# A change to a kernel

A Trainium2 kernel in Tile for eight cores. Each change is traced through the code before it is run; then its result is given, and at the end why.

## The inputs

From the reference program:

~~~python
D_MODEL = 1024
BATCH = 1
SEQ = 1024
DEPTH = 1
D_CONV_A = D_MODEL
D_CONV_B = D_MODEL
K_SHORT = 3
K_CONF = 31
D_IN = 3 * D_CONV_A + 2 * D_CONV_B + 2 * D_MODEL
N_GROUPS = 4
EXPERTS_PER_GROUP = 8
N_EXPERTS = N_GROUPS * EXPERTS_PER_GROUP
TOP_K = 2
D_EXPERT = D_MODEL // 2
BLOCK_ROWS = 128
RMS_EPS = 1e-6
LN_EPS = 1e-5
kernel_name = "hybrid_shortconv_conformer_hmoe_block"
_drawn_inputs = setup_float32
def setup_float32(seed: int = 0) -> dict:
    key = jax.random.key(0)
    ks = jax.random.split(key, 24)
    D, L = D_MODEL, DEPTH
    def nrm(k, shape, scale):
        return jax.random.normal(k, shape, jnp.float32) * scale
    return {
        "x": nrm(ks[0], (BATCH, SEQ, D), 1.0),
        "c": nrm(ks[1], (BATCH, D), 1.0),
        "w_ada": nrm(ks[2], (L, D, 6 * D), 0.5 * D ** -0.5),
        "b_ada": nrm(ks[3], (L, 6 * D), 0.02),
        "g_norm1": 1.0 + nrm(ks[4], (L, D), 0.05),
        "w_in": nrm(ks[5], (L, D, D_IN), D ** -0.5),
        "conv_a": nrm(ks[6], (L, K_SHORT, D_CONV_A), K_SHORT ** -0.5),
        "w_a_out": nrm(ks[7], (L, D_CONV_A, D), D_CONV_A ** -0.5),
        "conv_b": nrm(ks[8], (L, K_CONF, D_CONV_B), K_CONF ** -0.5),
        "b_conv_b": nrm(ks[9], (L, D_CONV_B), 0.02),
        "ln_conv_g": 1.0 + nrm(ks[10], (L, D_CONV_B), 0.05),
        "ln_conv_b": nrm(ks[11], (L, D_CONV_B), 0.02),
        "w_b_out": nrm(ks[12], (L, D_CONV_B, D), D_CONV_B ** -0.5),
        "w_o": nrm(ks[13], (L, D, D), D ** -0.5),
        "g_norm2": 1.0 + nrm(ks[14], (L, D), 0.05),
        "w_router_g": nrm(ks[15], (L, D, N_GROUPS), D ** -0.5),
        "b_router_g": nrm(ks[16], (L, N_GROUPS), 0.01),
        "w_router_e": nrm(ks[17], (L, D, N_EXPERTS), D ** -0.5),
        "b_router_e": nrm(ks[18], (L, N_EXPERTS), 0.01),
        "w_gate": nrm(ks[19], (L, N_EXPERTS, D, D_EXPERT), D ** -0.5),
        "w_up": nrm(ks[20], (L, N_EXPERTS, D, D_EXPERT), D ** -0.5),
        "w_down": nrm(ks[21], (L, N_EXPERTS, D_EXPERT, D), D_EXPERT ** -0.5),
        "g_final": 1.0 + nrm(ks[22], (D,), 0.05),
    }
def setup_float32(seed=0):
    import zlib
    import numpy as np
    out = dict(_drawn_inputs(seed))
    spreads = {}
    factors = {'b_conv_b': 8.0,
     'ln_conv_g': 6.513,
     'ln_conv_b': 8.0,
     'g_norm2': 3.245,
     'b_router_g': 8.0,
     'b_router_e': 6.962}
    for name, (base, spread) in spreads.items():
        noise = np.random.default_rng([zlib.crc32(name.encode()), seed]).standard_normal(out[name].shape)
        drawn = base * np.exp(spread * noise) if base else spread * noise
        out[name] = __import__('jax').numpy.asarray(drawn.astype(out[name].dtype))
    for name, factor in factors.items():
        out[name] = (out[name] * factor).astype(out[name].dtype)
    return out
def setup_inputs():
    return {k: jnp.asarray(v).astype(jnp.bfloat16) for k, v in setup_float32(0).items()}
~~~

## The kernel

This version passes the check below. Parts that the changes do not touch are left out, as marked.

~~~python
from concourse import mybir
import concourse.bass as bass
from concourse import masks
from concourse.replica_groups import get_cc_xor_peer_info
BF = mybir.dt.bfloat16
F32 = mybir.dt.float32
F16 = mybir.dt.float16
U32 = mybir.dt.uint32
I32 = mybir.dt.int32
ALU = mybir.AluOpType
ACTF = mybir.ActivationFunctionType
RG = [list(range(8))]
ALL = ("core_a", "core_b", "hbm")
class Pinned:
    def __init__(self, tc, engine):
        self.tc, self.engine = tc, engine
    def __getattr__(self, name):
        call = getattr(self.engine, name)
        def pinned(*a, **k):
            ins = call(*a, **k)
            return ins if ins is None else self.tc.keep_in_program_order(ins)
        return pinned
def input_shard_spec():
    return {
        "conv_a": (None, None, ALL),
        "conv_b": (None, None, ALL),
        "b_conv_b": (None, ALL),
        "w_gate": (None, ALL, None, None),
        "w_up": (None, ALL, None, None),
        "w_down": (None, ALL, None, None),
    }
def kernel(tc, ins, outs):
    nc = tc.nc
    with nc.allow_non_contiguous_dma(reason="small vectors"):
        _body(tc, nc, ins, outs)
def _body(tc, nc, ins, outs):
    from contextlib import ExitStack
    es = ExitStack()
    with es:
        cst = es.enter_context(tc.tile_pool(name="cst", bufs=1))
        wp = es.enter_context(tc.tile_pool(name="wp", bufs=1))
        wk = es.enter_context(tc.tile_pool(name="wk", bufs=1))
        ps = es.enter_context(tc.tile_pool(name="ps", bufs=1, space=bass.MemoryType.PSUM))
        dr = es.enter_context(tc.tile_pool(name="dr", bufs=1, space=bass.MemoryType.DRAM))
        arena = wp.tile([128, 6, 8192], BF, name="arena")
        def big(slot, dt=BF):
            a = arena[:, slot, :]
            return a if dt == BF else a.bitcast(dt)
        def t2(name, shape, dt):
            return wk.tile(shape, dt, name=name, tag="t2", bufs=9)
        def t4(name, shape, dt=F32):
            return wk.tile(shape, dt, name=name, tag="t4", bufs=4)
        def t8(name, shape, dt):
            return wk.tile(shape, dt, name=name, tag="t8", bufs=3)
        def bank(dtype=F32):
            n = 512 if dtype == F32 else 1024
            return ps.tile([128, n], dtype, name="bank", tag="bank", bufs=8)
        V, A, T, G, Q = (Pinned(tc, e) for e in (nc.vector, nc.scalar, nc.tensor, nc.gpsimd, nc.sync))
        queue = []
        def dep(a, b):
            tc.add_manual_dep(a.ins, b.ins.name, mybir.DependencyInfo(mybir.DependencyClass.Sync, mybir.DependencyReason.DATA),
                              reason="pace")
        def bulk(out, in_, window=4, after=None):
            d = Q.dma_start(out=out, in_=in_)
            if after is not None:
                dep(d, after)
            if len(queue) >= window:
                dep(d, queue[-window])
            queue.append(d)
            return d
        ug = wk.tile([128, 1056], F16, name="ug")
        nc.vector.memset(ug[:], 0.0)
        def warm(n):
            p = bank()
            for _ in range(n):
                T.matmul(p[:], idb[:], ug[:, 0:512], start=True, stop=True)
        pid = nc.sync.partition_id()
        vecA = cst.tile([16, 128], BF, name="vecA")
        nc.scalar.dma_start(out=vecA[0:8, :], in_=ins["c"].rearrange("o (k p) -> (o k) p", p=128))
        nc.scalar.dma_start(out=vecA[8:16, :], in_=ins["g_norm1"].rearrange("o (k p) -> (o k) p", p=128))
        cb = cst.tile([8, 512], BF, name="cb")
        nc.vector.memset(cb[:], 0.0)
        cva = cst.tile([28, 128], BF, name="cva")
        nc.scalar.dma_start(out=cb[0:7, :].rearrange("g (s c) -> g s c", s=4), in_=ins["conv_b"][0, 0:28, :].rearrange("(g s) c -> g s c", s=4))
        nc.scalar.dma_start(out=cb[7:8, 0:384].rearrange("g (s c) -> g s c", s=3), in_=ins["conv_b"][0, 28:31, :].rearrange("(g s) c -> g s c", s=3))
        nc.scalar.dma_start(out=cva[0:3, :], in_=ins["conv_a"][0])
        nc.scalar.dma_start(out=cva[3:4, :], in_=ins["b_conv_b"][:])
        nc.gpsimd.dma_start(out=cva[4:12, :], in_=ins["ln_conv_g"].rearrange("o (k p) -> (o k) p", p=128))
        nc.gpsimd.dma_start(out=cva[12:20, :], in_=ins["ln_conv_b"].rearrange("o (k p) -> (o k) p", p=128))
        nc.gpsimd.dma_start(out=cva[20:28, :], in_=ins["g_norm2"].rearrange("o (k p) -> (o k) p", p=128))
        wada1 = t4("wada1", [128, 8, 256], BF)
        w_ada = ins["w_ada"][0].rearrange("(k p) f -> p k f", p=128)
        for q in range(2):
            bulk(wada1[:, 4 * q:4 * q + 4, :], w_ada[:, 4 * q:4 * q + 4, bass.ds(pid * 256, 256)])
        bada1 = cst.tile([2, 256], BF, name="bada1")
        nc.vector.memset(bada1[:], 0.0)
        nc.sync.dma_start(out=bada1[0:1, :], in_=ins["b_ada"][:, bass.ds(pid * 256, 256)])
        xr_t = big(0)
        xr = xr_t.rearrange("p (n d) -> p n d", n=8)
# ... lines 100 to 102 left out
        B_, C_, X_, U_, V_, GA_, GB_ = range(7)
# ... lines 104 to 106 left out
        def load_win(s):
            bulk(win[:, s, :, :], w_in[:, s, :, bass.ds(pid * 128, 128)])
        load_win(V_)
        load_win(U_)
# ... lines 111 to 114 left out
        for q in range(4):
            bulk(wada2[:, 2 * q:2 * q + 2, :], w_ada[:, 2 * q:2 * q + 2, bass.ds(pid * 512 + 2048, 512)])
        bada2 = cst.tile([1, 512], BF, name="bada2")
        nc.sync.dma_start(out=bada2[:], in_=ins["b_ada"][:, bass.ds(pid * 512 + 2048, 512)])
        load_win(GA_)
        load_win(GB_)
        id32 = cst.tile([128, 128], F32, name="id32")
        idb = cst.tile([128, 128], BF, name="idb")
        with tc.high_priority():
            masks.make_identity(nc, id32[:])
            nc.vector.tensor_copy(idb[:], id32[:])
        idh = cst.tile([8, 8], F16, name="idh")
        nc.vector.tensor_copy(idh[:], id32[0:8, 0:8])
        onesb = cst.tile([128, 128], BF, name="onesb")
        nc.vector.memset(onesb[:], 1.0)
        mhalf = cst.tile([128, 8], F32, name="mhalf")
        nc.vector.memset(mhalf[:], -0.5)
        ones1 = cst.tile([1, 2], BF, name="ones1")
        nc.vector.memset(ones1[:], 0.0)
        nc.vector.memset(ones1[:, 0:1], 1.0)
        dum = cst.tile([128, 2], F32, name="dum")
# ... lines 136 to 138 left out
        vTa = cst.tile([128, 16], F32, name="vTa")
        V.tensor_copy(vTa[:], pv[:, 0:16])
        g1T = vTa[:, 8:16]
        scf = cst.tile([128, 8], F32, name="scf")
        A.activation(scf[:], vTa[:, 0:8], ACTF.Silu)
        scb = cst.tile([128, 8, 2], F16, name="scb")
# ... lines 145 to 151 left out
        ss = cst.tile([128, 8], F32, name="ss")
        rst = cst.tile([128, 8], F32, name="rst")
        dgx = wk.tile([128, 8, 128], F16, name="dgx", tag="dgx")
        hT_t = big(2, F16)
        hT = hT_t.rearrange("p (k t) -> p k t", k=8)
        def square(n, eng):
            junk = t2("junk", [128, 1024], BF)
            if eng is A:
                A.activation(junk[:], xr[:, n, :], ACTF.Square, accum_out=ss[:, n:n + 1])
            else:
                V.scalar_tensor_tensor(junk[:], xr[:, n, :], 1.0, xr[:, n, :], ALU.mult, ALU.mult, accum_out=ss[:, n:n + 1])
        def rst_of(a, b):
            V.tensor_scalar(rst[:, a:b], ss[:, a:b], 1.0 / 1024, 1e-6, ALU.mult, ALU.add)
            G.tensor_tensor(rst[:, a:b], rst[:, a:b], mhalf[:, a:b], ALU.pow)
        def dg_of(m, eng):
            if eng is A:
                A.activation(dgx[:, m, :], id32[:], ACTF.Copy, scale=rst[:, m:m + 1])
            else:
                V.tensor_scalar(dgx[:, m, :], id32[:], rst[:, m:m + 1], None, ALU.mult)
        square(0, A)
        mod1 = cst.tile([2, 256], F32, name="mod1")
        V.tensor_copy(mod1[:], pm[0:2, 0:256])
        modr = cst.tile([16, 256], F32, name="modr")
        with tc.collective(replica_groups=RG, shared_outs=[modr[:]], sems=1) as cc:
            inc = cc.remote_dma_broadcast_einops(modr[:], mod1[:], remote_sem=cc.sems[0], repeat="R p f -> S (R p) f")
            square(1, V)
# ... lines 178 to 188 left out
        def xhat(hf, ns, ks, banks):
            for n in ns:
                for k, p in zip(ks, banks):
                    T.matmul(p[:, n * 128:(n + 1) * 128], xr[:, 4 * hf + n, k * 128:(k + 1) * 128], dgx[:, 4 * hf + n, :], start=True, stop=True)
        def modulate(hf, ks, banks):
            for k, p in zip(ks, banks):
                o = hT[:, k, hf * 512:(hf + 1) * 512]
                if k % 2 == 0:
                    V.tensor_scalar(o, p[:], A1[:, k:k + 1], modT[:, k:k + 1], ALU.mult, ALU.add)
                else:
                    A.activation(o, p[:], ACTF.Identity, bias=modT[:, k:k + 1], scale=A1[:, k:k + 1])
        first = [bank() for _ in range(6)]
        xhat(0, range(4), range(6), first)
# ... lines 202 to 204 left out
        mrow = cst.tile([128, 2, 8, 2], F32, name="mrow")
        V.tensor_copy(mrow[:].rearrange("p j r h -> p (j r h)"), pmT[:, 0:32])
        modT_ = cst.tile([128, 8, 2], F32, name="modT")
        V.tensor_tensor(modT_[:].rearrange("p r j -> p j r"), mrow[:, :, :, 0], mrow[:, :, :, 1], ALU.add)
        modT = modT_[:].rearrange("p r j -> p (r j)")
        A1 = cst.tile([128, 8], F32, name="A1")
# ... lines 211 to 219 left out
        xo = cst.tile([128, 1024], BF, name="xo")
# ... lines 221 to 224 left out
        for t, nm in ((wa, "w_a_out"), (wb, "w_b_out"), (wo, "w_o")):
            v = ins[nm][0].rearrange("(k p) f -> p k f", p=128)
            for q in range(4):
                bulk(t[:, 2 * q:2 * q + 2, :], v[:, 2 * q:2 * q + 2, :])
        bulk(xo[:], ins["x"][0][bass.ds(pid * 128, 128), :])
        g2b = cst.tile([128, 1024], BF, name="g2b")
        bulk(g2b[:], ins["g_norm2"][:].to_broadcast([128, 1024]))
        wr = cst.tile([128, 8, 36], BF, name="wr")
        bulk(wr[:, :, 0:4], ins["w_router_g"][0].rearrange("(k p) f -> p k f", p=128))
        bulk(wr[:, :, 4:36], ins["w_router_e"][0].rearrange("(k p) f -> p k f", p=128))
        rb = cst.tile([128, 36], BF, name="rb")
        bulk(rb[:, 0:4], ins["b_router_g"][:].to_broadcast([128, 4]))
        bulk(rb[:, 4:36], ins["b_router_e"][:].to_broadcast([128, 32]))
        triu = cst.tile([128, 128], BF, name="triu")
        nc.gpsimd.affine_select(out=triu[:], in_=onesb[:], pattern=[[1, 128]], base=0, channel_multiplier=-1,
                                compare_op=ALU.is_gt, fill=0.0)
        iof = cst.tile([128, 128], F32, name="iof")
        nc.gpsimd.iota(iof[:], pattern=[[1, 128]], base=0, channel_multiplier=0, allow_small_or_imprecise_dtypes=True)
        thr = cst.tile([128, 8], F32, name="thr")
        nc.gpsimd.iota(thr[:], pattern=[[128, 8]], base=0, channel_multiplier=0, allow_small_or_imprecise_dtypes=True)
        iob = cst.tile([128, 128], BF, name="iob")
        nc.gpsimd.tensor_copy(iob[:], iof[:])
        tok = cst.tile([128, 8, 4], F32, name="tok")
        nc.gpsimd.iota(tok[:], pattern=[[128, 8], [0, 4]], base=0, channel_multiplier=1, allow_small_or_imprecise_dtypes=True)
        row_of = cst.tile([128, 8, 4], F32, name="row_of")
        for q in range(4):
            nc.gpsimd.iota(row_of[32 * q:32 * q + 32], pattern=[[32, 8], [0, 4]], base=256 * q, channel_multiplier=1,
                           allow_small_or_imprecise_dtypes=True)
        same4 = cst.tile([128, 128], F32, name="same4")
        nc.gpsimd.memset(same4[:], 1.0)
        for sign, base in ((1, 0), (-1, 3)):
            v4 = same4[:].rearrange("p (j c) -> p j c", c=4)
            nc.gpsimd.affine_select(out=v4, in_=v4, pattern=[[-4 * sign, 32], [0, 4]], base=base, channel_multiplier=sign,
                                    compare_op=ALU.is_ge, fill=0.0)
        epsc = cst.tile([128, 1], F32, name="epsc")
        nc.vector.memset(epsc[:], 1e-6)
        dump = cst.tile([128, 1], F32, name="dump")
        nc.gpsimd.iota(dump[:], pattern=[[1, 1]], base=1024, channel_multiplier=1, allow_small_or_imprecise_dtypes=True)
        wrf = cst.tile([128, 8, 36], F32, name="wrf")
        wrh = cst.tile([128, 2, 8, 36], BF, name="wrh")
        vals = cst.tile([128, 8, 4, 3], F16, name="vals")
        nc.gpsimd.tensor_copy(vals[:, :, :, 0], tok[:])
        pc = bank(BF)
        for s in range(4):
            for i in range(4):
                nc.tensor.transpose(pc[32 * s:32 * s + 32, 8 * i:8 * i + 8], cb[:, s * 128 + 32 * i:s * 128 + 32 * i + 32],
                                    idb[0:8, 0:8], tile_position=(0, 32 * s))
        nc.tensor.transpose(pc[:, 32:60], cva[:], idb[0:28, 0:28])
        cvT = cst.tile([128, 60], F32, name="cvT")
        nc.vector.tensor_copy(cvT[:], pc[:, 0:60])
        lng, lnb, g2T = cvT[:, 36:44], cvT[:, 44:52], cvT[:, 52:60]
        mask = cst.tile([128, 32], F32, name="mask")
        nc.gpsimd.tensor_tensor(mask[:], id32[:, 0:32], id32[:, 32:64], ALU.add)
        nc.gpsimd.tensor_tensor(mask[:], mask[:], id32[:, 64:96], ALU.add)
        nc.gpsimd.tensor_tensor(mask[:], mask[:], id32[:, 96:128], ALU.add)
        nc.gpsimd.tensor_scalar(mask[:], mask[:], 0.5, None, ALU.mult)
        Wd = cst.tile([128, 32, 32], BF, name="Wd")
        nc.vector.tensor_tensor(Wd[:], mask[:].unsqueeze(1).to_broadcast([128, 32, 32]),
                                cvT[:, 0:32].unsqueeze(2).to_broadcast([128, 32, 32]), ALU.mult)
        diag = cst.tile([128, 3, 128], BF, name="diag")
        for j in range(3):
            nc.vector.tensor_scalar(diag[:, j, :], idb[:], cvT[:, 32 + j:33 + j], None, ALU.mult)
        def zhalf(s, h, eng=nc.tensor):
            p = bank()
            for k in range(8):
                eng.matmul(p[:], win[:, s, k, :], hT[:, k, h * 512:(h + 1) * 512], start=(k == 0), stop=(k == 7))
            return p
        sv = t4("sv", [128, 1024])
        ca = t2("ca", [128, 1024], F16)
        ba = t2("ba", [128, 1024], F16)
        pa = wk.tile([128, 1026], F16, name="pa")
        nc.vector.memset(pa[:], 0.0)
        snd1 = t4("snd1", [128, 8, 2, 128], F16)
        rcv1 = cst.tile([128, 8, 2, 128], F16, name="rcv1")
        def second_half():
            for q in range(2):
                ks = range(4 * q, 4 * q + 4)
                banks = [bank() for _ in ks]
                xhat(1, range(4), ks, banks)
                modulate(1, ks, banks)
        u4 = t8("u4", [128, 4, 1052], F16)
        for h in range(2):
            c = slice(h * 512, (h + 1) * 512)
            z = zhalf(V_, h)
            nc.scalar.activation(sv[:, c], z[:], ACTF.Tanh, scale=0.5)
            z = zhalf(U_, h)
            nc.vector.scalar_tensor_tensor(ug[:, 15 + h * 512:15 + (h + 1) * 512], sv[:, c], 1.0, z[:], ALU.add, ALU.mult)
            if h == 0:
                second_half()
            lo, hi = ((0, 524), (524, 1052))[h]
            for i in range(4):
                for s in range(4):
                    eng = nc.scalar.copy if s == 3 else nc.vector.tensor_copy
                    eng(u4[32 * s:32 * s + 32, i, lo:hi], ug[32 * i:32 * i + 32, lo + s:hi + s])
            z = zhalf(C_, h)
            nc.scalar.copy(ca[:, c], z[:])
            z = zhalf(X_, h)
            nc.vector.tensor_tensor(pa[:, 1 + h * 512:1 + (h + 1) * 512], z[:], ca[:, c], ALU.mult)
            z = zhalf(B_, h)
            nc.scalar.copy(ba[:, c], z[:])
        pm2 = bank()
        for k in range(8):
            nc.tensor.matmul(pm2[0:1, :], scb[:, k, 0:1], wada2[:, k, :], start=(k == 0), stop=(k == 7))
        mod2 = cst.tile([1, 512], F16, name="mod2")
        nc.vector.tensor_tensor(mod2[:], pm2[0:1, :], bada2[:], ALU.add)
        modr2 = cst.tile([8, 512], F16, name="modr2")
        with tc.collective(replica_groups=RG, shared_outs=[modr2[:]], sems=1) as cc:
            inc = cc.remote_dma_broadcast_einops(modr2[:], mod2[:], remote_sem=cc.sems[0], repeat="R p f -> S (R p) f")
            cc.wait_inc(cc.sems[0], inc, acquire=[modr2[:]])
# ... lines 334 to 346 left out
        def a2a(dst, src):
            d = dst[:].rearrange("p r a t -> p r (a t)")
            s = src[:].rearrange("p r a t -> p r (a t)")
            with tc.collective(replica_groups=RG, shared_outs=[dst[:]], sems=1) as cc:
                inc = cc.remote_dma_broadcast_einops(d, s, remote_sem=cc.sems[0], rearrange="R p S f -> S p R f")
                cc.wait_inc(cc.sems[0], inc, acquire=[dst[:]])
# ... lines 353 to 355 left out
        def gate(i, h):
            z = zhalf((GA_, GB_)[i], h, T)
            A.activation(snd2[:, 4 * h:4 * h + 4, i, :], z[:].rearrange("p (s t) -> p s t", s=4), ACTF.Tanh, scale=0.5)
# ... lines 359 to 365 left out
        sh2T = cst.tile([128, 32], F16, name="sh2T")
# ... lines 367 to 372 left out
        cr = cst.tile([128, 36], F32, name="cr")
# ... lines 374 to 379 left out
        st = cst.tile([128, 4], F32, name="st")
# ... lines 381 to 385 left out
        ones32 = cst.tile([128, 128], F32, name="ones32")
# ... lines 387 to 391 left out
        part = dr.tile([1152, 1024], BF, name="part")
        zer = wk.tile([128, 1024], BF, name="zer", tag="dgx")
        nc.vector.memset(zer[:], 0.0)
        gu = [None] * 4
        dn = [None] * 4
        def load_gu(e, half, after=None):
            if half == 0:
                t = big(e)
                gu[e] = [t[:, 4096 * i:4096 * (i + 1)].rearrange("p (k f) -> p k f", k=8) for i in range(2)]
            v = ins[("w_gate", "w_up")[half]][0, e].rearrange("(k p) f -> p k f", p=128)
            for q in range(4):
                bulk(gu[e][half][:, 2 * q:2 * q + 2, :], v[:, 2 * q:2 * q + 2, :], after=after if q == 0 else None)
        def load_dn(e, after=None):
            if e % 2 == 0:
                t = big(4 + e // 2)
                dn[e:e + 2] = [t[:, 4096 * i:4096 * (i + 1)].rearrange("p (k f) -> p k f", k=4) for i in range(2)]
            v = ins["w_down"][0, e].rearrange("(k p) f -> p k f", p=128)
            for r in range(4):
                bulk(dn[e][:, r:r + 1, :], v[:, r:r + 1, :], after=after if r == 0 else None)
# ... lines 411 to 419 left out
        ohs = cst.tile([8, 8, 128], F16, name="ohs")
# ... lines 421 to 423 left out
        A2 = cst.tile([128, 1024], F32, name="A2")
        def row(j):
            p = bank()
            T.matmul(p[:], ohs[:, j, :], modr2[:], start=True, stop=True)
            return p
        def row_copy(dst, j, scale=1.0):
            for h in range(2):
                A.activation(dst[:, h * 512:(h + 1) * 512], row(j + h)[:], ACTF.Copy, scale=scale)
# ... lines 432 to 458 left out
        A2T = cst.tile([128, 8], F32, name="A2T")
# ... lines 460 to 473 left out
        x1 = cst.tile([128, 1024], F32, name="x1")
        ss2 = cst.tile([128, 8], F32, name="ss2")
        y2 = t4("y2", [128, 1024])
        xT = t4("xT", [128, 2, 8, 128], BF)
        pl = bank()
        cols = (slice(0, 512), slice(512, 768), slice(768, 1024))
# ... lines 480 to 484 left out
        def logits(c):
            for k in range(c.start // 128, c.stop // 128):
                for a, b in ((0, 0), (0, 1), (1, 0)):
                    T.matmul(pl[:, 0:36], xT[:, a, k, :], wrh[:, b, k, :], start=(k == 0 and a + b == 0), stop=(k == 7 and a == 1))
        turned = []
        def high(i):
            A.copy(xT[:, 0, turned[i][0], :], turned[i][1])
# ... lines 492 to 504 left out
        def low(i):
            ks, p = turned[i]
            V.tensor_tensor(xT[:, 1, ks, :], p, xT[:, 0, ks, :], ALU.subtract)
            logits(cols[i])
        high(1)
        high(2)
        low(0)
        V.tensor_reduce(ss2[:, 3:4], ss2[:, 0:3], mybir.AxisListType.X, ALU.add)
        V.tensor_scalar(ss2[:, 4:5], ss2[:, 3:4], 1.0 / 1024, 1e-6, ALU.mult, ALU.add)
        G.tensor_tensor(ss2[:, 5:6], ss2[:, 4:5], mhalf[:, 0:1], ALU.pow)
        low(1)
        low(2)
        rs2 = ss2[:, 5:6]
        h2b = t2("h2b", [128, 1024], BF)
        for h in range(2):
            c = slice(h * 512, (h + 1) * 512)
            V.scalar_tensor_tensor(h2b[:, c], y2[:, c], rs2, sh2[:, c], ALU.mult, ALU.add)
        h2all = dr.tile([1024, 1024], BF, name="h2all")
        lg = cst.tile([128, 40], F32, name="lg")
        V.memset(lg[:], -1e30)
        V.scalar_tensor_tensor(lg[:, 0:4], pl[:, 0:4], rs2, cr[:, 0:4], ALU.mult, ALU.add)
        le = cst.tile([128, 32], F32, name="le")
        V.scalar_tensor_tensor(le[:], pl[:, 4:36], rs2, cr[:, 4:36], ALU.mult, ALU.add)
        gm = cst.tile([128, 8], F32, name="gm")
        gi = cst.tile([128, 8], U32, name="gi")
        V.max_with_indices(gm[:], gi[:], lg[:, 0:8])
        r_ = cst.tile([128, 16], F32, name="r_")
        V.tensor_copy(r_[:, 0:1], gi[:, 0:1])
        V.tensor_scalar(r_[:, 1:2], gm[:, 0:1], -1.0, None, ALU.mult)
        ex = cst.tile([128, 4], F32, name="ex")
        A.activation(ex[:], lg[:, 0:4], ACTF.Exp, bias=r_[:, 1:2], accum_out=r_[:, 2:3])
        pen = cst.tile([128, 4], F32, name="pen")
        V.tensor_scalar(pen[:], iof[:, 0:4], r_[:, 0:1], -1e30, ALU.not_equal, ALU.mult)
        V.tensor_tensor(le[:].rearrange("p (g e) -> p g e", g=4), le[:].rearrange("p (g e) -> p g e", g=4),
                                pen[:].unsqueeze(2).to_broadcast([128, 4, 8]), ALU.add)
        em = cst.tile([128, 8], F32, name="em")
        ei = cst.tile([128, 8], U32, name="ei")
        V.max_with_indices(em[:], ei[:], le[:])
        V.tensor_copy(r_[:, 4:6], ei[:, 0:2])
        V.tensor_tensor(r_[:, 6:7], em[:, 1:2], em[:, 0:1], ALU.subtract)
        A.activation(r_[:, 7:8], r_[:, 6:7], ACTF.Exp)
        V.tensor_scalar(r_[:, 8:9], r_[:, 7:8], 1.0, r_[:, 2:3], ALU.add, ALU.mult)
        V.reciprocal(r_[:, 9:10], r_[:, 8:9])
        V.tensor_tensor(r_[:, 10:11], r_[:, 9:10], r_[:, 7:8], ALU.mult)
        A.activation(dum[:, 1:2], r_[:, 7:8], ACTF.Silu)
        w32 = cst.tile([128, 2, 32], F32, name="w32")
        V.tensor_scalar(w32[:, 0, :], iof[:, 0:32], r_[:, 4:5], r_[:, 9:10], ALU.is_equal, ALU.mult)
        V.tensor_scalar(w32[:, 1, :], iof[:, 0:32], r_[:, 5:6], r_[:, 10:11], ALU.is_equal, ALU.mult)
        ws = cst.tile([128, 8, 4], F32, name="ws")
        V.tensor_tensor(ws[:].rearrange("p s e -> p (s e)"), w32[:, 0, :], w32[:, 1, :], ALU.add)
        wl = cst.tile([128, 8, 4], F32, name="wl")
        halves = [h2all[:, 0:512], h2all[:, 512:1024]]
        with tc.collective(replica_groups=RG, shared_outs=[*halves, wl[:]], sems=3) as cc:
            for h in range(2):
                inc = cc.remote_dma_broadcast_einops(halves[h], h2b[:, h * 512:(h + 1) * 512], remote_sem=cc.sems[h], repeat="R p f -> S (R p) f")
# ... lines 560 to 564 left out
        sel = cst.tile([128, 8, 4], BF, name="sel")
        got_wl = nc.vector.tensor_scalar(sel[:], wl[:], 0.0, None, ALU.is_gt)
        load_dn(0, got_wl)
        nsel = cst.tile([128, 32], F32, name="nsel")
        nc.vector.tensor_scalar(nsel[:], wl[:].rearrange("p r e -> p (r e)"), 0.0, 4096.0, ALU.is_le, ALU.mult)
        def ranks(flags, n):
            p = bank()
            nc.tensor.matmul(p[:, 0:8 * n], triu[:], flags[:].rearrange("p r e -> p (r e)"), start=True, stop=False)
            for j in range(7):
                nc.tensor.matmul(p[:, n * (j + 1):8 * n], onesb[:], flags[:, j:j + 1, :].to_broadcast([128, 7 - j, n]), start=False, stop=(j == 6))
            return p
        prk = ranks(sel, 4)
        pcnt = bank()
        for R in range(8):
            nc.tensor.matmul(pcnt[:, 0:4], onesb[:], sel[:, R, :], start=(R == 0), stop=(R == 7))
        rk = cst.tile([128, 8, 4], F32, name="rk")
        nc.vector.tensor_tensor(rk[:].rearrange("p r e -> p (r e)"), prk[:, 0:32], nsel[:], ALU.add)
        rkb = cst.tile([128, 8, 4], BF, name="rkb")
        nc.vector.tensor_copy(rkb[:], rk[:])
        nc.vector.scalar_tensor_tensor(vals[:, :, :, 1], row_of[:], -1024.0, rk[:], ALU.add, ALU.subtract)
        nc.vector.tensor_copy(vals[:, :, :, 2], wl[:])
        over = cst.tile([128, 8], F32, name="over")
        nc.vector.memset(over[:], -1e9)
        V.tensor_scalar(over[:, 0:4], pcnt[:, 0:4], -128.0, None, ALU.add)
        ocnt = cst.tile([128, 34], F32, name="ocnt")
        overi = cst.tile([128, 3], I32, name="overi")
        gix = cst.tile([128, 4], U32, name="gix")
        six = cst.tile([128, 4], U32, name="six")
        wsl = cst.tile([128, 4], F32, name="wsl")
        xe_t = t8("xe", [128, 4, 1024], BF)
        xes = [xe_t[:, e, :] for e in range(4)]
        def slots(rank, val, ix, xe, between=lambda: None, n=128):
            S, pix = t2("S", [128, 8, 128], BF), bank()
            V.tensor_tensor(S[:, :, 0:n], iob[:, 0:n].unsqueeze(1).to_broadcast([128, 8, n]), rank.to_broadcast([128, 8, n]), ALU.is_equal)
            between()
            for R in range(8):
                T.matmul(pix[0:n, 0:3], S[:, R, 0:n], val(R), start=(R == 0), stop=(R == 7))
            gi_, si_, w_ = (t[0:n] for t in ix)
            A.copy(gi_, pix[0:n, 0:1])
            got = nc.gpsimd.indirect_dma_start(out=xe[0:n], out_offset=None, in_=h2all[:], in_offset=bass.IndirectOffsetOnAxis(ap=gi_, axis=0))
            A.activation(si_, pix[0:n, 1:2], ACTF.Identity, bias=dump[0:n, 0:1])
            A.copy(w_, pix[0:n, 2:3])
            return got
        engines = [mybir.EngineType.PE, mybir.EngineType.DVE, mybir.EngineType.Activation, mybir.EngineType.Pool, mybir.EngineType.SP]
        gots = []
        for e in range(4):
            gots.append(slots(rkb[:, :, e:e + 1], lambda R: vals[:, R, e, :], [t[:, e:e + 1] for t in (gix, six, wsl)], xes[e]))
            if e < 3:
                warm(2)
        load_gu(2, 1, gots[0])
        load_dn(1)
        for h in range(2):
            load_gu(3, h)
        load_dn(2)
        load_dn(3)
        gfq = cst.tile([128, 256], BF, name="gfq")
        bulk(gfq[:], ins["g_final"].rearrange("(c f) -> c f", c=4).unsqueeze(0).to_broadcast([32, 4, 256]))
        x1d = dr.tile([128, 1024], F32, name="x1d")
        x1q = t4("x1q", [128, 4, 256])
        bulk(x1d[:], x1[:])
        bulk(x1q[:], x1d[:].rearrange("(q p) (c f) -> (p c) q f", q=4, c=4))
        XT = [t2("xeT", [128, 8, 128], BF) for _ in range(2)]
        def front(xe, xeT, n=128):
            p = bank(BF)
            for k in range(8):
                T.transpose(p[:, k * n:(k + 1) * n], xe[0:n, k * 128:(k + 1) * 128], idb[0:n, 0:n])
            A.copy(xeT[:, :, 0:n], p[:, 0:8 * n].rearrange("p (k t) -> p k t", k=8))
        def mid(w, xeT, n=128):
            pg, pu = bank(), bank()
            sg = t2("sg", [128, 4, 128], F32)
            hh = t2("hh", [128, 4, 128], BF)
            gv, uv = (p[:, 0:4 * n].rearrange("p (j t) -> p j t", j=4) for p in (pg, pu))
            for js in ((0, 1), (2, 3)):
                for half, p in enumerate((gv, uv)):
                    for j in js:
                        for k in range(8):
                            T.matmul(p[:, j, :], w(half, k, j), xeT[:, k, 0:n], start=(k == 0), stop=(k == 7))
                r = slice(js[0], js[1] + 1)
                A.activation(sg[:, r, 0:n], gv[:, r, :], ACTF.Silu)
                V.tensor_tensor(hh[:, r, 0:n], uv[:, r, :], sg[:, r, 0:n], ALU.mult)
            return hh
        chunks = (slice(0, 512), slice(512, 768), slice(768, 1024))
        def back(w, hh, weight, ix, n=128):
            Y = t2("Y", [128, 1024], BF)
            py = [bank() for _ in chunks]
            for i, ks in ((0, (0, 1)), (1, (0, 1)), (0, (2, 3)), (1, (2, 3)), (2, range(4))):
                c = chunks[i]
                for k in ks:
                    T.matmul(py[i][0:n, 0:c.stop - c.start], hh[:, k, 0:n], w(k, c), start=(k == 0), stop=(k == 3))
            for p, c in zip(py, chunks):
                V.scalar_tensor_tensor(Y[0:n, c], p[0:n, 0:c.stop - c.start], weight[0:n], gt2[0:n, c], ALU.mult, ALU.mult)
            nc.gpsimd.indirect_dma_start(out=part[:], out_offset=bass.IndirectOffsetOnAxis(ap=ix[0:n], axis=0),
                                         in_=Y[0:n], in_offset=None, compute_op=ALU.add)
        rk2 = cst.tile([128, 8, 4], F32, name="rk2")
        om = cst.tile([128, 8], F32, name="om")
        oi = cst.tile([128, 8], U32, name="oi")
        oh = cst.tile([128, 5], F32, name="oh")
        orw = cst.tile([128, 2, 8, 4], F32, name="orw")
        ors = cst.tile([128, 2, 8, 1], F32, name="ors")
        orb = cst.tile([128, 8, 1], BF, name="orb")
        oval = cst.tile([128, 8, 3], F16, name="oval")
        oix = cst.tile([128, 1], U32, name="oix")
        osix = cst.tile([128, 2], U32, name="osix")
        ow = cst.tile([128, 2], F32, name="ow")
        oxe = [t2("oxe", [128, 1024], BF) for _ in range(2)]
        oxT = t2("oxT", [128, 8, 128], BF)
        def over_slots(b, between=lambda: None, n=128):
            V.max_with_indices(om[:], oi[:], over[:])
            V.tensor_copy(oh[:, 4:5], oi[:, 0:1])
            V.tensor_copy(overi[:, 1 + b:2 + b], oi[:, 0:1])
            V.tensor_scalar(oh[:, 0:4], iof[:, 0:4], oh[:, 4:5], None, ALU.is_equal)
            V.tensor_tensor(orw[:, 0], rk2[:], oh[:, 0:4].unsqueeze(1).to_broadcast([128, 8, 4]), ALU.mult)
            V.tensor_tensor(orw[:, 1], wl[:], oh[:, 0:4].unsqueeze(1).to_broadcast([128, 8, 4]), ALU.mult)
            V.tensor_reduce(ors[:], orw[:], mybir.AxisListType.X, ALU.add)
            V.tensor_copy(orb[:], ors[:, 0])
            V.scalar_tensor_tensor(oval[:, :, 1:2], row_of[:, :, 0:1], -1024.0, ors[:, 0], ALU.add, ALU.subtract)
            V.tensor_copy(oval[:, :, 2:3], ors[:, 1])
            slots(orb[:], lambda R: oval[:, R, :], [oix[:], osix[:, b:b + 1], ow[:, b:b + 1]], oxe[b][:], between, n)
            V.scalar_tensor_tensor(over[:, 0:4], oh[:, 0:4], -float(n), over[:, 0:4], ALU.mult, ALU.add)
            V.scalar_tensor_tensor(rk2[:], oh[:, 0:4].unsqueeze(1).to_broadcast([128, 8, 4]), -float(n), rk2[:], ALU.mult, ALU.add)
        def over_e(b):
            return nc.values_load(overi[0:1, 1 + b:2 + b], engines=engines[:1], min_val=0, max_val=3)
        def over_mid(b, n=128):
            e = over_e(b)
            return mid(lambda half, k, j: arena[:, bass.ds(e, 1), half * 4096 + k * 512 + j * 128:half * 4096 + k * 512 + j * 128 + 128].rearrange("p s f -> p (s f)"), oxT, n)
        dnv = arena[:, 4:6, :].rearrange("p s (h k f) -> p (s h) k f", h=2, k=4)
        def over_back(b, hh, n=128):
            e = over_e(b)
            back(lambda k, c: dnv[:, bass.ds(e, 1), k, c].rearrange("p s f -> p (s f)"), hh, ow[:, b:b + 1], osix[:, b:b + 1], n)
        def main(e):
            return mid(lambda half, k, j: gu[e][half][:, k, j * 128:(j + 1) * 128], XT[e % 2])
        def finish(e, hh):
            back(lambda k, c: dn[e][:, k, c], hh, wsl[:, e:e + 1], six[:, e:e + 1])
        V.tensor_scalar(rk2[:], rk[:], -128.0, None, ALU.add)
        V.tensor_copy(oval[:, :, 0:1], tok[:, :, 0:1])
        def fronts():
            front(xes[0], XT[0])
            front(xes[1], XT[1])
        over_slots(0, fronts, 64)
        V.tensor_scalar(ocnt[:, 0:1], om[:, 0:1], 0.0, None, ALU.is_gt)
        V.tensor_tensor(ocnt[:, 1:33].rearrange("p (e i) -> p e i", e=4), over[:, 0:4].unsqueeze(2).to_broadcast([128, 4, 8]),
                        thr[:].unsqueeze(1).to_broadcast([128, 4, 8]), ALU.is_gt)
        V.tensor_reduce(ocnt[:, 33:34], ocnt[:, 0:33], mybir.AxisListType.X, ALU.add)
        V.tensor_copy(overi[:, 0:1], ocnt[:, 33:34])
        more = nc.values_load(overi[0:1, 0:1], engines=engines, min_val=0, max_val=33)
        finish(0, main(0))
        front(xes[2], XT[0])
        finish(1, main(1))
        front(xes[3], XT[1])
        front(oxe[0], oxT, 64)
        finish(2, main(2))
        with tc.If(more > 0):
            over_back(0, over_mid(0, 64), 64)
            with tc.If(more > 1):
                over_slots(1)
        finish(3, main(3))
        with tc.If(more > 1):
            front(oxe[1], oxT)
            over_slots(0)
            over_back(1, over_mid(1))
            with tc.If(more > 2):
                front(oxe[0], oxT)
                over_slots(1)
                over_back(0, over_mid(0))
                with tc.If(more > 3):
                    with tc.For_i(3, more, 1):
                        front(oxe[1], oxT)
                        over_back(1, over_mid(1))
                        over_slots(1)
        A.activation(dum[:, 0:1], epsc[:], ACTF.Sqrt)
        warm(12)
        mrc_t, oall_t = big(0), big(1)
        mrc = mrc_t.rearrange("p (q r f) -> p q r f", q=4, r=8)
        oall = oall_t.rearrange("p (q r f) -> p q r f", q=4, r=8)
        o_v = outs[0][0].rearrange("(r q p) (c f) -> (p c) q r f", r=8, q=4, c=4)
        parts = [mrc[:, q] for q in range(4)]
        mine = [oall[:, q, 0, :] for q in range(4)]
        pieces = [oall[:, q, 1:8, :] for q in range(4)]
        x2 = t4("x2", [128, 4, 256])
        ss3 = cst.tile([128, 12], F32, name="ss3")
        def norm_a(q):
            V.tensor_tensor(x2[:, q, :], psums[q][:, 0:256], x1q[:, q, :], ALU.add)
            junk = t2("junk3", [128, 512], F32)
            V.scalar_tensor_tensor(junk[:, 0:256], x2[:, q, :], 1.0, x2[:, q, :], ALU.mult, ALU.mult, accum_out=ss3[:, q:q + 1])
        def norm_b(q):
            T.matmul(psums[q][:, 256:257], same4[:], ss3[:, q:q + 1], start=True, stop=True)
            A.activation(ss3[:, 4 + q:5 + q], psums[q][:, 256:257], ACTF.Sqrt, scale=1.0 / 1024, bias=epsc[:])
        def norm_c(q):
            V.reciprocal(ss3[:, 8 + q:9 + q], ss3[:, 4 + q:5 + q])
            V.scalar_tensor_tensor(mine[q], x2[:, q, :], ss3[:, 8 + q:9 + q], gfq[:], ALU.mult, ALU.mult)
        psums = []
        def add_up(q, rs):
            for R in rs:
                T.matmul(psums[q][:, 0:256], idb[:], mrc[:, q, R, :], start=(R == 0), stop=(R == 7))
        def send(cc, qs):
            for arm in tc.SwitchCoreId([mybir.EngineType.Pool, mybir.EngineType.SP], n=128):
                rank = arm.logical % 8
                if rank == 0:
                    inc = sum(bin(get_cc_xor_peer_info(arm.logical + q, q).peer_dma_mask).count("1") for q in range(1, 8))
                    for q in qs:
                        cc.wait_inc(cc.sems[4 + q], inc, acquire=[pieces[q]])
                        nc.sync.dma_start(out=o_v[:, q], in_=oall[:, q])
                else:
                    to = get_cc_xor_peer_info(arm.logical, rank)
                    for q in qs:
                        cc.remote_dma(oall[:, q, rank, :], mine[q], remote_sem=cc.sems[4 + q], pid=to.peer_pid,
                                      routing_id=to.peer_routing_id, dma_engine_mask=to.peer_dma_mask)
        with tc.collective(replica_groups=RG, shared_outs=parts + pieces, sems=8) as cc:
            for q in range(4):
                inc = cc.remote_dma_broadcast_einops(parts[q], part[256 * q:256 * q + 256, :].rearrange("t (c f) -> (t c) f", c=4),
                                                     remote_sem=cc.sems[q], rearrange="R (S p) f -> S p R f")
            for q in range(4):
                cc.wait_inc(cc.sems[q], inc, acquire=[parts[q]])
                psums.append(bank())
                add_up(q, range(8))
                if q:
# ... lines 781 to 790 left out
~~~

## The check

Each version is built for the chip and then run in the instruction-level simulator with its race detector on. The run must end, and the outputs must be finite and agree with the reference within bounds. A version can fail by a data race, a semaphore race, a deadlock, NaN or inf, wrong values, a read of memory that it has not written, or a refusal by the build. The simulator fills memory that was never written with NaN and refuses most reads of bytes that still belong to an earlier tile. Tile gives a tile its slot at its first write; tiles of one tag take their slots in the order in which the code first writes them, while other ready work may be reordered; a deadlock over slots is found when the kernel is built.

## Change 1, to the kernel above

~~~diff
--- before.py
+++ after.py
@@ -47,7 +47,7 @@
             a = arena[:, slot, :]
             return a if dt == BF else a.bitcast(dt)
         def t2(name, shape, dt):
-            return wk.tile(shape, dt, name=name, tag="t2", bufs=9)
+            return wk.tile(shape, dt, name=name, tag="t2", bufs=11)
         def t4(name, shape, dt=F32):
             return wk.tile(shape, dt, name=name, tag="t4", bufs=4)
         def t8(name, shape, dt):
@@ -244,6 +244,8 @@
         nc.gpsimd.iota(thr[:], pattern=[[128, 8]], base=0, channel_multiplier=0, allow_small_or_imprecise_dtypes=True)
         iob = cst.tile([128, 128], BF, name="iob")
         nc.gpsimd.tensor_copy(iob[:], iof[:])
+        iob2 = cst.tile([128, 64], BF, name="iob2")
+        nc.gpsimd.tensor_scalar(iob2[:], iof[:, 0:64], 128.0, None, ALU.add)
         tok = cst.tile([128, 8, 4], F32, name="tok")
         nc.gpsimd.iota(tok[:], pattern=[[128, 8], [0, 4]], base=0, channel_multiplier=1, allow_small_or_imprecise_dtypes=True)
         row_of = cst.tile([128, 8, 4], F32, name="row_of")
@@ -262,7 +264,7 @@
         nc.gpsimd.iota(dump[:], pattern=[[1, 1]], base=1024, channel_multiplier=1, allow_small_or_imprecise_dtypes=True)
         wrf = cst.tile([128, 8, 36], F32, name="wrf")
         wrh = cst.tile([128, 2, 8, 36], BF, name="wrh")
-        vals = cst.tile([128, 8, 4, 3], F16, name="vals")
+        vals = cst.tile([128, 8, 4, 4], F16, name="vals")
         nc.gpsimd.tensor_copy(vals[:, :, :, 0], tok[:])
         pc = bank(BF)
         for s in range(4):
@@ -585,24 +587,30 @@
         nc.vector.tensor_copy(vals[:, :, :, 2], wl[:])
         over = cst.tile([128, 8], F32, name="over")
         nc.vector.memset(over[:], -1e9)
-        V.tensor_scalar(over[:, 0:4], pcnt[:, 0:4], -128.0, None, ALU.add)
-        ocnt = cst.tile([128, 34], F32, name="ocnt")
+        V.tensor_scalar(over[:, 0:4], pcnt[:, 0:4], -192.0, None, ALU.add)
+        ocnt = cst.tile([128, 37], F32, name="ocnt")
+        V.tensor_scalar(ocnt[:, 33:37], pcnt[:, 0:4], 128.0, None, ALU.is_gt)
+        V.tensor_tensor(ocnt[:, 0:32].rearrange("p (e i) -> p e i", e=4), over[:, 0:4].unsqueeze(2).to_broadcast([128, 4, 8]),
+                        thr[:].unsqueeze(1).to_broadcast([128, 4, 8]), ALU.is_gt)
+        V.tensor_reduce(ocnt[:, 32:33], ocnt[:, 0:32], mybir.AxisListType.X, ALU.add)
+        flag = cst.tile([128, 5], I32, name="flag")
+        V.tensor_copy(flag[:], ocnt[:, 32:37])
         overi = cst.tile([128, 3], I32, name="overi")
         gix = cst.tile([128, 4], U32, name="gix")
         six = cst.tile([128, 4], U32, name="six")
         wsl = cst.tile([128, 4], F32, name="wsl")
         xe_t = t8("xe", [128, 4, 1024], BF)
         xes = [xe_t[:, e, :] for e in range(4)]
-        def slots(rank, val, ix, xe, between=lambda: None, n=128):
+        def slots(rank, val, ix, xe, between=lambda: None, n=128, iota=iob, col=1):
             S, pix = t2("S", [128, 8, 128], BF), bank()
-            V.tensor_tensor(S[:, :, 0:n], iob[:, 0:n].unsqueeze(1).to_broadcast([128, 8, n]), rank.to_broadcast([128, 8, n]), ALU.is_equal)
+            V.tensor_tensor(S[:, :, 0:n], iota[:, 0:n].unsqueeze(1).to_broadcast([128, 8, n]), rank.to_broadcast([128, 8, n]), ALU.is_equal)
             between()
             for R in range(8):
-                T.matmul(pix[0:n, 0:3], S[:, R, 0:n], val(R), start=(R == 0), stop=(R == 7))
+                T.matmul(pix[0:n, 0:4], S[:, R, 0:n], val(R), start=(R == 0), stop=(R == 7))
             gi_, si_, w_ = (t[0:n] for t in ix)
             A.copy(gi_, pix[0:n, 0:1])
             got = nc.gpsimd.indirect_dma_start(out=xe[0:n], out_offset=None, in_=h2all[:], in_offset=bass.IndirectOffsetOnAxis(ap=gi_, axis=0))
-            A.activation(si_, pix[0:n, 1:2], ACTF.Identity, bias=dump[0:n, 0:1])
+            A.activation(si_, pix[0:n, col:col + 1], ACTF.Identity, bias=dump[0:n, 0:1])
             A.copy(w_, pix[0:n, 2:3])
             return got
         engines = [mybir.EngineType.PE, mybir.EngineType.DVE, mybir.EngineType.Activation, mybir.EngineType.Pool, mybir.EngineType.SP]
@@ -662,13 +670,17 @@
         orw = cst.tile([128, 2, 8, 4], F32, name="orw")
         ors = cst.tile([128, 2, 8, 1], F32, name="ors")
         orb = cst.tile([128, 8, 1], BF, name="orb")
-        oval = cst.tile([128, 8, 3], F16, name="oval")
+        oval = cst.tile([128, 8, 4], F16, name="oval")
+        nc.vector.memset(oval[:], 0.0)
         oix = cst.tile([128, 1], U32, name="oix")
         osix = cst.tile([128, 2], U32, name="osix")
         ow = cst.tile([128, 2], F32, name="ow")
-        oxe = [t2("oxe", [128, 1024], BF) for _ in range(2)]
+        oxe = [t2("oxe", [128, 1024], BF) for _ in range(4)]
+        oix4 = cst.tile([128, 4], U32, name="oix4")
+        osix4 = cst.tile([128, 4], U32, name="osix4")
+        ow4 = cst.tile([128, 4], F32, name="ow4")
         oxT = t2("oxT", [128, 8, 128], BF)
-        def over_slots(b, between=lambda: None, n=128):
+        def over_slots(b):
             V.max_with_indices(om[:], oi[:], over[:])
             V.tensor_copy(oh[:, 4:5], oi[:, 0:1])
             V.tensor_copy(overi[:, 1 + b:2 + b], oi[:, 0:1])
@@ -679,58 +691,61 @@
             V.tensor_copy(orb[:], ors[:, 0])
             V.scalar_tensor_tensor(oval[:, :, 1:2], row_of[:, :, 0:1], -1024.0, ors[:, 0], ALU.add, ALU.subtract)
             V.tensor_copy(oval[:, :, 2:3], ors[:, 1])
-            slots(orb[:], lambda R: oval[:, R, :], [oix[:], osix[:, b:b + 1], ow[:, b:b + 1]], oxe[b][:], between, n)
-            V.scalar_tensor_tensor(over[:, 0:4], oh[:, 0:4], -float(n), over[:, 0:4], ALU.mult, ALU.add)
-            V.scalar_tensor_tensor(rk2[:], oh[:, 0:4].unsqueeze(1).to_broadcast([128, 8, 4]), -float(n), rk2[:], ALU.mult, ALU.add)
+            slots(orb[:], lambda R: oval[:, R, :], [oix[:], osix[:, b:b + 1], ow[:, b:b + 1]], oxe[b][:])
+            V.scalar_tensor_tensor(over[:, 0:4], oh[:, 0:4], -128.0, over[:, 0:4], ALU.mult, ALU.add)
+            V.scalar_tensor_tensor(rk2[:], oh[:, 0:4].unsqueeze(1).to_broadcast([128, 8, 4]), -128.0, rk2[:], ALU.mult, ALU.add)
         def over_e(b):
             return nc.values_load(overi[0:1, 1 + b:2 + b], engines=engines[:1], min_val=0, max_val=3)
-        def over_mid(b, n=128):
+        def over_mid(b):
             e = over_e(b)
-            return mid(lambda half, k, j: arena[:, bass.ds(e, 1), half * 4096 + k * 512 + j * 128:half * 4096 + k * 512 + j * 128 + 128].rearrange("p s f -> p (s f)"), oxT, n)
+            return mid(lambda half, k, j: arena[:, bass.ds(e, 1), half * 4096 + k * 512 + j * 128:half * 4096 + k * 512 + j * 128 + 128].rearrange("p s f -> p (s f)"), oxT)
         dnv = arena[:, 4:6, :].rearrange("p s (h k f) -> p (s h) k f", h=2, k=4)
-        def over_back(b, hh, n=128):
+        def over_back(b, hh):
             e = over_e(b)
-            back(lambda k, c: dnv[:, bass.ds(e, 1), k, c].rearrange("p s f -> p (s f)"), hh, ow[:, b:b + 1], osix[:, b:b + 1], n)
-        def main(e):
-            return mid(lambda half, k, j: gu[e][half][:, k, j * 128:(j + 1) * 128], XT[e % 2])
+            back(lambda k, c: dnv[:, bass.ds(e, 1), k, c].rearrange("p s f -> p (s f)"), hh, ow[:, b:b + 1], osix[:, b:b + 1])
+        def main(e, xT=None, n=128):
+            return mid(lambda half, k, j: gu[e][half][:, k, j * 128:(j + 1) * 128], XT[e % 2] if xT is None else xT, n)
         def finish(e, hh):
             back(lambda k, c: dn[e][:, k, c], hh, wsl[:, e:e + 1], six[:, e:e + 1])
-        V.tensor_scalar(rk2[:], rk[:], -128.0, None, ALU.add)
+        def more_slots(e):
+            slots(rkb[:, :, e:e + 1], lambda R: vals[:, R, e, :], [t[:, e:e + 1] for t in (oix4, osix4, ow4)], oxe[e][:], n=64, iota=iob2, col=3)
+        def more_of(e):
+            with tc.If(has_more[e] > 0):
+                front(oxe[e], oxT, 64)
+                back(lambda k, c: dn[e][:, k, c], main(e, oxT, 64), ow4[:, e:e + 1], osix4[:, e:e + 1], 64)
+        V.tensor_scalar(vals[:, :, :, 3], vals[:, :, :, 1], 128.0, None, ALU.add)
+        V.tensor_scalar(rk2[:], rk[:], -192.0, None, ALU.add)
         V.tensor_copy(oval[:, :, 0:1], tok[:, :, 0:1])
-        def fronts():
-            front(xes[0], XT[0])
-            front(xes[1], XT[1])
-        over_slots(0, fronts, 64)
-        V.tensor_scalar(ocnt[:, 0:1], om[:, 0:1], 0.0, None, ALU.is_gt)
-        V.tensor_tensor(ocnt[:, 1:33].rearrange("p (e i) -> p e i", e=4), over[:, 0:4].unsqueeze(2).to_broadcast([128, 4, 8]),
-                        thr[:].unsqueeze(1).to_broadcast([128, 4, 8]), ALU.is_gt)
-        V.tensor_reduce(ocnt[:, 33:34], ocnt[:, 0:33], mybir.AxisListType.X, ALU.add)
-        V.tensor_copy(overi[:, 0:1], ocnt[:, 33:34])
-        more = nc.values_load(overi[0:1, 0:1], engines=engines, min_val=0, max_val=33)
+        _, (blocks, *has_more) = nc.values_load_multi_w_load_instructions(flag[0:1, 0:5], engines=engines, min_val=0, max_val=32)
+        front(xes[0], XT[0])
+        front(xes[1], XT[1])
+        more_slots(0)
         finish(0, main(0))
         front(xes[2], XT[0])
+        more_slots(1)
+        more_of(0)
         finish(1, main(1))
         front(xes[3], XT[1])
-        front(oxe[0], oxT, 64)
+        more_slots(2)
+        more_of(1)
         finish(2, main(2))
-        with tc.If(more > 0):
-            over_back(0, over_mid(0, 64), 64)
-            with tc.If(more > 1):
+        more_slots(3)
+        more_of(2)
+        more_of(3)
+        finish(3, main(3))
+        with tc.If(blocks > 0):
+            over_slots(0)
+            with tc.If(blocks > 1):
                 over_slots(1)
-        finish(3, main(3))
-        with tc.If(more > 1):
-            front(oxe[1], oxT)
-            over_slots(0)
-            over_back(1, over_mid(1))
-            with tc.If(more > 2):
-                front(oxe[0], oxT)
-                over_slots(1)
-                over_back(0, over_mid(0))
-                with tc.If(more > 3):
-                    with tc.For_i(3, more, 1):
-                        front(oxe[1], oxT)
-                        over_back(1, over_mid(1))
-                        over_slots(1)
+            front(oxe[0], oxT)
+            over_back(0, over_mid(0))
+            with tc.If(blocks > 1):
+                front(oxe[1], oxT)
+                over_back(1, over_mid(1))
+                with tc.For_i(2, blocks, 1):
+                    over_slots(0)
+                    front(oxe[0], oxT)
+                    over_back(0, over_mid(0))
         A.activation(dum[:, 0:1], epsc[:], ACTF.Sqrt)
         warm(12)
         mrc_t, oall_t = big(0), big(1)
~~~

### Trace

1. Hunks in order.
- `t2`: `bufs=9` becomes 11, in pool `wk`.
- `iob2`: new [128, 64] BF tile, written on GpSimd as `iof + 128`.
- `vals`: [128, 8, 4, 3] becomes [128, 8, 4, 4], F16.
- `over` is now count − 192. `ocnt` is 37 wide, and a new `flag` [128, 5] I32 is added.
- `slots` gains `iota` and `col`. Its matmul output goes from `pix[0:n, 0:3]` to `pix[0:n, 0:4]`.
- `oval` becomes 4 wide with a memset. `oxe` becomes 4 tiles; `oix4`, `osix4`, `ow4` are new.
- `over_slots`, `over_mid` and `over_back` lose `n`. `more_slots`, `more_of` and `has_more` are added, the main sequence is reordered, and the `If` nest is rebuilt around `blocks`.

2. Space. The widest `t2` tiles are 2048 bytes per partition (`ca` 1024 × 2, `S` 8 × 128 × 2, `sg` 512 × 4), so two more slots add 4096 bytes. Small tiles add, before each slot is padded to 32 bytes: `iob2` 128, `vals` 64, `oval` 16, `flag` 20, `ocnt` 12 and 48 for `oix4`, `osix4` and `ow4`. The left-out lines hold tiles, among them the one behind `gt2` and `sh2`, so the total cannot be formed. This remains a modest risk with no printed line against it.

3. `iob2`. `nc.gpsimd.tensor_scalar(iob2[:], iof[:, 0:64], 128.0, None, ALU.add)` reads SBUF and writes SBUF, which GpSimd may do. Its input `iof` is written by the iota just above on the same engine. The Trainium skill's GPSIMD page warns that consecutive Pool instructions are no barrier between Q7 cores, but each lane here reads only its own partition, and Tile tracks the read-after-write as well. Values 128 to 191 are exact in bf16. Closed.

4. `flag` and counts. `over` is written before the `is_gt` against `thr`. `ocnt[:, 32:33]` reduces columns 0 to 31, all just written; columns 33 to 36 come from `pcnt`, and `flag` copies 32 to 36. Every column of `flag` has a writer. For a count of 330, `over` is 138: `thr` 0 and 128 pass, giving two blocks. For 192, `over` is 0 and none pass. `blocks` is at most 32, matching `max_val=32`. Each of those Vector instructions takes at most one tensor from PSUM. The behaviour of `values_load_multi_w_load_instructions` beyond its printed arguments is not shown.

5. Who writes `vals` before `slots` reads it? The writers, in code order:
- `nc.gpsimd.tensor_copy(vals[:, :, :, 0], tok[:])`
- `nc.vector.scalar_tensor_tensor(vals[:, :, :, 1], row_of[:], -1024.0, rk[:], ...)`
- `nc.vector.tensor_copy(vals[:, :, :, 2], wl[:])`
- `V.tensor_scalar(vals[:, :, :, 3], vals[:, :, :, 1], 128.0, None, ALU.add)`

The last stands after the definition of `more_of`, far below the loop `for e in range(4): gots.append(slots(...))`. No memset of `vals` is printed; left-out lines before it was widened had no fourth column to fill, and no hunk falls in them.

6. The first trip of that loop: e = 0, n = 128, col = 1. `val(R)` is `lambda R: vals[:, R, e, :]`, now four columns. At R = 0 the matmul is `T.matmul(pix[0:128, 0:4], S[:, 0, 0:128], vals[:, 0, 0, :], start=True)`. Its moving operand holds elements 0 to 3 of `vals[:, 0, 0]`, and element 3 has no writer yet. A middle trip, e = 1 and R = 4, reads `vals[:, 4, 1, 3]`; the last, e = 3 and R = 7, reads `vals[:, 7, 3, 3]`. All 32 reads take a never-written column.

7. Could reordering rescue it? The column-3 write is traced after those reads, so Tile records a write-after-read and holds it behind the matmuls. `V` and `T` are also wrapped in `Pinned`, which passes each of their instructions to `tc.keep_in_program_order`. No schedule puts the write first.

8. Does the unused result make it harmless? With col = 1, `si_` reads `pix[0:n, 1:2]`, and the other two copies read columns 0 and 2. Column 3 of `pix` is dropped, so outputs would not carry the NaN. But the PE still reads the bytes, and a zero in `S` does not remove a NaN from the product. The check lists a read of unwritten memory as a failure by itself, so the discarded column does not excuse it.

9. Does `oval` have the same gap? `nc.vector.memset(oval[:], 0.0)` covers its fourth column before `over_slots`. That path closes.

10. Second-block arithmetic. After the late write, column 3 is row − 1024 − rank + 128. For rank 128 + p the bias `dump` adds 1024 + p, giving row. A slot without a token gives 1024 + p, inside `part`'s 1152 rows. Ranks through 191 are exact in bf16, and unselected tokens sit 4096 higher, outside the comparison. `rk2` is rank − 192, so the remaining blocks start where this one ends. Correct.

11. `t2` occupancy. Even if four `oxe`, two `XT` and `oxT` were all held at once they would make 7, leaving at least 4 slots for `S`, `sg`, `hh` and `Y`. `more_slots(0)` first writes `oxe[0]` before `more_of(0)` writes `oxT`. Eleven suffice on the printed order.

12. The block nest. For blocks = 1, `over_slots(0)`, front and back run once. For 2, slot sets 0 and 1 are made and each consumed. For 3, `For_i(2, 3)` makes one trip on set 0; for 32 it makes 30. `overi[:, 0:1]` lost its writer, but readers use only `1 + b`. Each `over_e(b)` follows its `over_slots(b)`. Closed.

13. Weighing. The fault of steps 5 to 7 lies on the unconditional path, on every core and schedule, before any expert matmul. A space refusal at build could come sooner, and it is unproved. The fault's nature is a read of memory never written. The forecast is a failure at the first `slots` matmul, on column 3 of `vals`.

Verdict before the run: it reads memory that it has not written, or goes out of bounds (chance of passing: 5 in 100).

### Result

The version read memory that it had not written, or went out of bounds.

~~~text
concourse.bass_interp.WorkerFailure: Worker process crashed during simulation: 1 (exit code 1), 2 (exit code 1), 3 (exit code 1), 4 (exit code 1), 5 (exit code 1), 6 (exit code 1), 7 (exit code 1), 8 (exit code 1)
Worker 1 raised RuntimeError: Attempt to read data for sbuf tensor vals_344 (id: 57) accessed memory that's partially uninitialized
(The other workers' errors are in this exception's `raised`, and on stderr.)
~~~

## Trying a fix

Steps 5 and 6 found this: the uninitialized part of `vals_344` is column 3, read by the four-column matmul in `slots` before its only writer. The repair supplies that column before the `gots` loop; writing it after column 1 keeps the second-block indices, which a memset there would only delay.

~~~diff
--- before.py
+++ after.py
@@ -586,4 +586,5 @@
         nc.vector.scalar_tensor_tensor(vals[:, :, :, 1], row_of[:], -1024.0, rk[:], ALU.add, ALU.subtract)
         nc.vector.tensor_copy(vals[:, :, :, 2], wl[:])
+        V.tensor_scalar(vals[:, :, :, 3], vals[:, :, :, 1], 128.0, None, ALU.add)
         over = cst.tile([128, 8], F32, name="over")
         nc.vector.memset(over[:], -1e9)
@@ -714,5 +715,4 @@
                 front(oxe[e], oxT, 64)
                 back(lambda k, c: dn[e][:, k, c], main(e, oxT, 64), ow4[:, e:e + 1], osix4[:, e:e + 1], 64)
-        V.tensor_scalar(vals[:, :, :, 3], vals[:, :, :, 1], 128.0, None, ALU.add)
         V.tensor_scalar(rk2[:], rk[:], -192.0, None, ALU.add)
         V.tensor_copy(oval[:, :, 0:1], tok[:, :, 0:1])
~~~

Column 3 now has its final value before any `slots` matmul, and its source column 1 is written two lines above. Selected values stay exact in F16 and unselected ones stay finite, so a zero in `S` removes them. No tile or byte is added. What remains is what the first fault hid: the five loaded values held across the `If` blocks, and `oxT` first written inside a conditional. Neither has a printed line against it. Chance of passing: 77 in 100.

The patched version passed the check.

The run confirms that the early write ends the refused read and that the loads, the `If` nest and the space also pass; an arm of the nest that these inputs do not enter was only built, and the patched version was not run on a chip. The patch cures the fault and keeps the whole change, with one Vector instruction moved ahead of the first `slots`. A memset of column 3 before the loop, with the late write kept, would also end the read and give the same indices, only written later. Reading three columns in the first loop would also do.

## Why change 1 failed

The rule comes from the check: a matmul like this one may not read bytes that nothing has written, whether or not the result is used. Before the change `vals` had three columns and `slots` read three, each with a writer above the first loop.

By the code only the checker objects (not run on a chip): with `col=1` nothing reads `pix` column 3 of those matmuls, stale bytes reach that column alone, and each later `slots` starts afresh with `start=(R == 0)`.

The trace in hindsight. The forecast was right. Steps 5 and 6 decided it, and step 7 shut out reordering. Recounted: 32 reads, 4096 bytes for two slots, at most 7 held and at least 4 free, two blocks for a count of 330, 30 trips for 32. Step 2 left the space total open, since left-out lines hold tiles; the result shows that the build found room. Step 5's claim that left-out lines do not fill column 3 was an inference, which the message bears out. Step 4's doubt about the multi-value load is not settled by the failure, but the patched version keeps that call and passes. The trace named no second fault, and none showed.

To carry over. When a tile gains a column and a shared helper is widened to read it, check for every caller that the new column's writer comes before that caller's read, even where the caller discards the result.
